# A change to a kernel

A Trainium2 kernel in raw Bass. Each change is traced through the code before it is run; then its result is given, and at the end why.

## The inputs

From the reference program:

~~~python
D_MODEL = 1024
BATCH = 1
SEQ = 512
DEPTH = 2
GRID_W = 64
CTX_LEN = 256
N_MIXERS = 2
N_A_LAYERS = (DEPTH + 1) // 2
N_B_LAYERS = DEPTH // 2
CHUNK = 64
EPS = 1e-6
N_MOD = 6
A_HEADS = 8
A_DK = D_MODEL // 16
A_DV = D_MODEL // 8
A_PROJ = 2 * A_HEADS * A_DK + 2 * A_HEADS * A_DV + 4 * A_HEADS
CONV_W = 5
B_HEADS = 8
B_DK = D_MODEL // B_HEADS
B_DV = D_MODEL // B_HEADS
B_PROJ = 2 * B_HEADS * B_DK + 2 * B_HEADS * B_DV
ROPE_BASE = 10000.0
N_EXPERTS = 16
EXPERT_FF = D_MODEL
CAPACITY_FACTOR = 2
DEPTH_2 = 1
MIX_WIDTH = D_MODEL
DA_HEADS = 4
DA_QK_DIM = 64
DA_V_DIM = 2 * DA_QK_DIM
DA_WIDTH = DA_HEADS * DA_V_DIM
GLA_HEADS = 4
GLA_V_DIM = 64
GLA_K_DIM = GLA_V_DIM // 2
GLA_WIDTH = GLA_HEADS * GLA_V_DIM
GLA_GATE_RANK = 16
GLA_GATE_NORM = 16.0
GLA_CHUNK = 64
POOL_WINDOWS = (2, 4, 8, 16)
POOL_GROUPS = 4
POOL_WIDTH = MIX_WIDTH - DA_WIDTH - GLA_WIDTH
POOL_GROUP_DIM = POOL_WIDTH // POOL_GROUPS
DA_Q_COLS = DA_HEADS * 2 * DA_QK_DIM
DA_V_COLS = DA_WIDTH
def setup_inputs(seed=0):
    out = dict(first_inputs(seed))
    for name, value in second_inputs(seed + 1).items():
        if name != "x":
            out[name + "_2"] = value
    return out
def setup_inputs(seed=0):
    import zlib
    import numpy as np
    out = dict(_drawn_inputs(seed))
    spreads = {}
    factors = {'norm_mix_g': 4.553,
     'norm_ffn_g': 4.888,
     'mlstm_conv_b': 8.0,
     'mlstm_igate_b': 8.0,
     'mlstm_head_norm_g': 5.833,
     'ret_group_norm_g': 8.0,
     'lambda_vecs_2': 5.166,
     'gla_gate_b_2': 5.596}
    for name, (base, spread) in spreads.items():
        noise = np.random.default_rng([zlib.crc32(name.encode()), seed]).standard_normal(out[name].shape)
        drawn = base * np.exp(spread * noise) if base else spread * noise
        out[name] = jnp.asarray(drawn.astype(out[name].dtype))
    for name, factor in factors.items():
        out[name] = (out[name] * factor).astype(out[name].dtype)
    return out
~~~

## The kernel

This version passes the check below. Parts that the changes do not touch are left out, as marked.

~~~python
from contextlib import ExitStack
import numpy as np
import concourse.bass as bass
from concourse import mybir
F32 = mybir.dt.float32
U32 = mybir.dt.uint32
ACT = mybir.ActivationFunctionType
ALU = mybir.AluOpType
AX_X = mybir.AxisListType.X
P = 128
D = 1024
KT = D // P
LAT, CTX = 512, 256
# ... lines 14 to 22 left out
EXPERTS = 16
CAP_LAT, CAP_CTX = 2 * LAT // EXPERTS, 2 * CTX // EXPERTS
GROUP = 32
# ... lines 26 to 65 left out
    def __init__(self, eng, sem, at=0):
        self.eng, self.sem, self.at = eng, sem, at
# ... lines 68 to 79 left out
        self.mod = sb("mod", [P, DEPTH, 2, N_MOD * KT, 1])
# ... lines 81 to 87 left out
        at = VEC_AT[name]
        return self.vec[:, at:at + n, 0]
def square_sums(ctx, nc, K, name, parts, ready, sq=None, pairs=False):
    if sq is None:
        sq = ctx.enter_context(nc.sbuf_tensor(f"{name}_sq", [P, 2, TOK], F32))
    def squares(act, sig, c=None):
        if pairs:
            which = [u for u in ((2 * c - 2, 2 * c - 1) if c < len(parts) // 2 - 1 else range(2 * c - 2, 2 * c + 2)) if u >= 0]
        else:
            which = range(len(parts))
        for u in which:
            k, a, b = parts[u]
            ready(act, sig, u)
            if u >= 2:
                act.wait_ge(sig["sq_summed"], u - 1)
            act.activation(sq[:, u % 2, a:b], K.x[:, k, a:b], ACT.Square).then_inc(sig["sq_squared"], 1)
    def sums(pool, sig):
        step = Steps(pool, sig["sq_summed"])
# ... lines 106 to 116 left out
        self.first = [0]
        for w, _, _ in layers:
# ... lines 119 to 123 left out
        self.sig = Signals(nc, name)
        self.landed = [self.sig[f"landed_{s}"] for s in range(self.SLOTS)]
        self.at = 0
        self.asked = 0
    def place(self, g):
        layer = max(n for n in range(len(self.layers)) if self.first[n] <= g)
        return layer, g - self.first[layer]
# ... lines 131 to 133 left out
        _, kt, cols = self.layers[self.at]
# ... lines 135 to 143 left out
    def wait(self, eng, c):
        g = self.first[self.at] + c
        eng.wait_ge(self.landed[g % self.SLOTS], 16 * (g // self.SLOTS + 1))
# ... lines 147 to 154 left out
        self.K, self.dram, self.sig, self.parts = K, dram, sig, parts
        self.w = sb("ada_w", [P, KT, D])
        self.row = sb("ada_row", [P, D // 4])
        self.ps, self.ps_t = pb("ada_ps", [P, 512]), pb("ada_pst", [P, 512])
    def products(self, pe, n, landed):
        sig = self.sig
# ... lines 161 to 175 left out
        sig, K = self.sig, self.K
        layer, part = self.parts[n]
        dve.wait_ge(sig["ada_turned"], n + 1)
        turned = self.ps_t[:, 0:2 * P].rearrange("p (b c r) -> p c b r", b=2, c=4)
        at = VEC_AT["ada_b"] + layer * 48 + part * KT
# ... lines 181 to 195 left out
    def __init__(self, nc, ctx, K, dram, sig, name, parts, room=None, rooms=None):
        sb = lambda n, s: ctx.enter_context(nc.sbuf_tensor(f"{name}_{n}", s, F32))
        self.K, self.dram, self.sig, self.parts = K, dram, sig, parts
        self.rooms = rooms or [(sb("ada_w", [P, 2, D])[:] if room is None else room).rearrange("p q (c n) -> p q c n", c=4)]
        self.row = sb("ada_row", [P, D // 4])
        self.bank = bank = ctx.enter_context(nc.psum_tensor(f"{name}_ada_ps", [P, 512], F32))
        self.ps, self.ps_t = bank[:, 0:256], bank[:, 256:512]
# ... lines 203 to 206 left out
        layer, part = self.parts[m // self.PIECES]
# ... lines 208 to 211 left out
        sig = self.sig
# ... lines 213 to 234 left out
        self.K, self.dram, self.sig, self.rooms = K, dram, Signals(nc, "late"), (sixth, last)
# ... lines 236 to 242 left out
        self.row, self.ps, self.ps_t = row, bank[:, 0:256], bank[:, 256:512]
    def tensor(self, pe):
        sig = self.sig
# ... lines 246 to 258 left out
        dve.tensor_copy(self.row[:], self.ps).then_inc(self.sig["row"], 1)
    def finish(self, dve):
        K = self.K
        dve.wait_ge(self.sig["turned"], 1)
        turned = self.ps_t.rearrange("p (b c r) -> p c b r", b=2, c=4)
# ... lines 264 to 267 left out
def first_stage(nc, K, dram, prefetch):
    sig = Signals(nc, "first")
    with ExitStack() as ctx:
        mods = Modulations(nc, ctx, K, dram, sig, "mod0", [(0, 1)])
        ps_q = ctx.enter_context(nc.psum_tensor("first_psq", [P, 1024], F32))
        ps_c = ctx.enter_context(nc.psum_tensor("first_psc", [P, 512], F32))
# ... lines 274 to 328 left out
def seven(nc, K, dram, name, feed, rhs, sums, evacuate, make=True, by_token=False, mods=(), room=None, on_scalar=None,
          after=None, beside=None, limit=None, norm=None):
    _, kt, cols = feed.layers[feed.at]
    pair = by_token or cols == P
    half, hk = rhs.shape[2] // 2, kt // 2
    width = cols if pair else cols // 2
    groups = feed.chunks() // (2 if pair else 1)
    per = half // P if by_token else 1
    items = [(g, t) for g in range(groups) for t in range(per)]
    N = width if by_token else half
    sig = Signals(nc, name)
# ... lines 340 to 355 left out
    with ExitStack() as ctx:
        S = ctx.enter_context(nc.sbuf_tensor(f"{name}_s", [P, 2, 3, hk, width], F32))
        keep = ctx.enter_context(nc.sbuf_tensor(f"{name}_keep", [P, 4, N], F32))
        first, fifth, U, V = (keep[:, n] for n in range(4))
        ps = ctx.enter_context(nc.psum_tensor(f"{name}_ps", [P, 7, 512], F32))
        side = SideModulations(nc, ctx, K, dram, sig, name, mods, room) if mods else None
        bank = lambda c, n: ps[:, 6 if n == 3 else 3 * (c % 2) + n, 0:N]
# ... lines 363 to 532 left out
    for room, n, half in rooms:
# ... lines 534 to 554 left out
    def __init__(self, K, segments, gain, shift, given=False, late=None):
        self.K, self.segments, self.gain, self.shift, self.given, self.late = K, segments, gain, shift, given, late
        self.tiles = segments[-1][1] // P
    def begin(self, nc, ctx, sig, name, ps, columns):
        self.sig, self.ps, self.columns = sig, ps, columns
# ... lines 560 to 562 left out
    def wait(self, eng, k):
        eng.wait_ge(self.sig["normed"], k + 1)
    def tensor(self, pe):
        K, sig = self.K, self.sig
# ... lines 567 to 577 left out
        K, sig = self.K, self.sig
# ... lines 579 to 593 left out
        K, sig, n = self.K, self.sig, self.tiles
# ... lines 595 to 614 left out
        self.K, self.once = K, once
    def begin(self, nc, ctx, sig, name, ps, columns):
        self.sig, self.ps = sig, ps
# ... lines 618 to 620 left out
    def wait(self, eng, k):
        eng.wait_ge(self.sig["normed"], k + 1)
# ... lines 623 to 628 left out
        K, sig = self.K, self.sig
# ... lines 630 to 634 left out
        K, sig = self.K, self.sig
# ... lines 636 to 651 left out
def modulated_norm(K, layer, part, segments, given=False, late=None):
    return Norm(K, segments, lambda r, k: K.gain[:, layer, part, r, k, :],
                lambda r, k: K.mod[:, layer, r, 3 * part * KT + k, :], given, late)
def sums_beside(ctx, nc, K, name, width):
    squares, sums = square_sums(ctx, nc, K, name, [(k, 0, width) for k in range(KT)],
                                lambda eng, sig, u: eng.wait_ge(sig["c12" if u % 2 == 0 else "c21"], u // 2 + 1), pairs=True)
    return {"scalar": squares, "gpsimd": sums}
def add_gated(K, layer, part):
    def evacuate(dve, step, n, a, b, psum, extra):
        cuts = [a] + [LAT] * (a < LAT < b) + [b]
        for a0, b0 in zip(cuts, cuts[1:]):
            gate = K.mod[:, layer, int(a0 >= LAT), (3 * part + 2) * KT + n, :]
            xv = K.x[:, n, a0:b0]
# ... lines 665 to 681 left out
GATE, UP, DOWN = 0, 1, 2
def route(nc, K, dram, layer, nt, streams, router, router_landed, sorting, sorting_landed, ids, shift_rows, first_gather,
# ... lines 684 to 686 left out
    sig = Signals(nc, name)
    with ExitStack() as ctx:
# ... lines 689 to 696 left out
        R = first_row[-1]
        G = sum(n for _, n in copies) // 2
# ... lines 699 to 702 left out
        place = sb("place", [R, 2 * 8])
# ... lines 704 to 712 left out
        turned = [ps[:, 0:G * EXPERTS].rearrange("p (g e) -> p g e", e=EXPERTS) for ps in (ps_l, ps_c)]
        offsets = ps_l[:, 96:96 + EXPERTS * len(streams)].rearrange("p (r e) -> p r e", e=EXPERTS)
        columns = ps_c[:, 0:nt]
# ... lines 716 to 721 left out
        units = [(tt, half) for tt in range(nt) for half in range(2)]
        with nc.Block(no_gpsimd_drain=True) as block:
# ... lines 724 to 731 left out
            def _(pe):
# ... lines 733 to 754 left out
                def turn_h(u):
                    tt, half = units[u]
                    pe.wait_ge(sig["gained"], 4 * half + 4)
# ... lines 758 to 771 left out
                for r in range(len(streams)):
                    for k in range(KT):
                        q, half = k // 2, k % 2
# ... lines 775 to 777 left out
                for n in range(2):
# ... lines 779 to 781 left out
                    mm.then_inc(sig["turned"], 1)
# ... lines 783 to 806 left out
            def _(pool):
                pool.wait_ge(sig["h_stored"], 16 * nt)
                pool.wait_ge(sig["ids"], len(streams))
                first_gather(pool)
            @block.vector
            def _(dve):
# ... lines 813 to 821 left out
                dve.tensor_copy(offset[:, 0:len(streams)], offset_ps).then_inc(sig["offset_out"], 1)
# ... lines 823 to 861 left out
                dve.tensor_tensor(lists[:, 0], spread(place), mine, ALU.mult).then_inc(sig["lists"], 1)
                dve.tensor_tensor(lists[:, 1], spread(best), mine, ALU.mult).then_inc(sig["lists"], 1)
                dve.wait_ge(sig["turned"], 1)
# ... lines 865 to 869 left out
                dve.tensor_copy(ids["place"][:, :, :, 0], turned[0])
                dve.wait_ge(sig["turned"], 2)
# ... lines 872 to 874 left out
    parts, at = [], 0
# ... lines 876 to 879 left out
class Experts:
    BESIDE = (((), (0, 1, 2), (3, 4, 11), (5, 6, 12)), ((0, 1, 2, 3, 4, 5, 6, 18), (10,), (11,), (12,)))
    def __init__(self, nc, K, dram, layer, room, slots):
        self.layer, self.room, self.SLOTS, self.dram = layer, room, slots, dram
        self.sig = Signals(nc, f"moe{layer}")
# ... lines 885 to 899 left out
        self.first_chunk = {what: 4 * n for n, what in enumerate(order)}
# ... lines 901 to 903 left out
    def home(self, n):
        at = self.slot(n)
        return self.homes[at] if at < self.SLOTS else self.guests[at - self.SLOTS]
    def wait(self, pe, n):
        pe.wait_ge(self.landed[self.slot(n)], 16 if n < self.AHEAD else 16 * ((n - self.AHEAD) // self.SLOTS + 2))
# ... lines 909 to 926 left out
def experts_stage(nc, K, dram, layer, segments, W):
    nt = LT if len(segments) == 1 else TT
    both = nt == TT
    ns = CAP_LAT + (CAP_CTX if both else 0)
    G = ns // GROUP
    name = f"moe{layer}"
    streams = [(0, LT, 0, CAP_LAT)] + ([(LT, TT, CAP_LAT, ns)] if both else [])
    h_rows = dram[f"h_rows{layer}"]
    QUARTER = D // 4
    LAST, LATE = EXPERTS - 1, EXPERTS - 2
    first_chunk = W.first_chunk
    used_up = lambda e, part: first_chunk[e, part] + 4
    with ExitStack() as ctx:
# ... lines 940 to 942 left out
        place = sb("place", [P, G, EXPERTS, 1])
        for n in range(len(W.homes), W.SLOTS):
            W.homes.append(sb(f"slot_{n}", [P, 2, D])[:])
        sig = W.sig
# ... lines 947 to 960 left out
        with ExitStack() as sub:
            sbs = lambda n, s: sub.enter_context(nc.sbuf_tensor(f"{name}_{n}", s, F32))
            xs = sbs("xs", [P, 2, G, QUARTER])
            silu, hid, hid_t = sbs("silu", [P, G, QUARTER]), sbs("hid", [P, G, QUARTER]), sbs("hid_t", [P, G, QUARTER])
            y = sbs("y", [P, G, QUARTER]) if both else None
            count = sbs("count", [P, LAT])
            alone_y = (tail[:, G * QUARTER:3 * G * QUARTER].rearrange("p (a g n) -> p a g n", a=2, g=G) if both else
                       sbs("alone_y", [P, 2, G, QUARTER]))
            last_y = alone_y[:, LAST % 2]
            onehot = sbs("onehot", [P, 2, G, LAT])
            sq = W.room[:, 0:4 * D].rearrange("p (n t) -> p n t", t=LAT)
# ... lines 972 to 975 left out
            kept_sums = sbs("kept_sums", [P, len(streams) * P])
            acc_tok = K.h[:].rearrange("p k t -> p (k t)")[:, 0:nt * D].rearrange("p (t c) -> p t c", c=D)
            lat_ps = lambda part: ps[:, 2 * part]
            ctx_ps = lambda part: ps[:, 2 * part + 1, 0:QUARTER]
            def group_ps(part, g):
                return ps[:, 2 * part, g * QUARTER:(g + 1) * QUARTER] if g < 2 else ctx_ps(part)
            def product(pe, e, part, chunks=range(4), groups=range(G)):
                for c in chunks:
                    n = first_chunk[e, part] + c
                    W.wait(pe, n)
                    weights = W.home(n)
                    if len(weights.shape) == 3:
                        weights = weights.rearrange("p m (q c) -> p m q c", q=4)
                    for m in range(2):
                        k = 2 * c + m
                        for g in groups:
                            turned = hid_t[:, g] if part == DOWN else xs[:, e % 2, g]
                            for q in range(4):
                                mm = pe.matmul(group_ps(part, g)[32 * q:32 * q + 32], turned[:, k * GROUP:(k + 1) * GROUP],
                                               weights[:, m, q],
                                               start=(k == 0 and g != 1), stop=(k == KT - 1), skip_group_check=True)
# ... lines 997 to 1009 stand in the diff
                    sp.dma_start(count[:], dram["count"]).then_inc(sig["count"], 16)
                    for n in range(W.AHEAD, len(W.source)):
                        last_user = n - W.AHEAD if n < W.AHEAD + W.SLOTS else n - W.SLOTS
                        sp.wait_ge(sig["w_used"], last_user + 1)
                        W.load(sp, n)
                @block.gpsimd
                def _(pool):
                    def add_up(e):
# ... lines 1018 to 1020 left out
                        if e >= 1:
                            pool.wait_ge(sig["added"], 16 * G * e)
                        acc = dram[f"acc{layer}"]
                        for g in range(G):
                            pool.indirect_dma_start(out=acc, out_offset=bass.IndirectOffsetOnAxis(rows_id[:, g, e:e + 1], 0),
                                                    in_=y[:, g], in_offset=None, compute_op=ALU.add).then_inc(sig["added"], 16)
                    for e in range(LAST):
                        pool.wait_ge(sig["xs"], G + e)
                        gather(pool, e + 1)
                        if both and e >= 1:
                            add_up(e - 1)
                @block.tensor
                def _(pe):
                    def add_alone(e, batch):
                        at = ROUND * ALONE.index(e) + batch[0] // 4
                        if at >= 1:
                            pe.wait_ge(sig["alone_summed"], 4 * at)
                        if both:
                            for u in batch:
                                r, dt = units[u]
                                t0, t1, _, _ = streams[r]
                                for tt in range(t0, t1):
# ... lines 1043 to 1074 stand in the diff
                        pe.wait_ge(sig["xs"], g + 1)
                        product(pe, 0, GATE, groups=(g,))
                    for e in range(LAST):
                        if e >= 1:
                            pe.wait_ge(sig["hid"], e)
                        product(pe, e, UP)
                        if not both and e >= 1:
                            pe.wait_ge(sig["onehot"], G * e)
                            pe.wait_ge(sig["y"], e)
                            add_alone(e - 1, batches[0])
                        pe.wait_ge(sig["xs"], G + e + 1)
                        pe.wait_ge(sig["silu"], e + 1)
                        product(pe, e + 1, GATE)
                        if not both and e >= 1:
                            add_alone(e - 1, batches[1])
                        pe.wait_ge(sig["hid_t"], e + 1)
                        if e >= 1:
# ... lines 1092 to 1118 stand in the diff
                    mm.then_inc(sig["sums_turned"], 1)
                @block.scalar
                def _(act):
                    def gate(e):
                        act.wait_ge(sig["w_used"], used_up(e, GATE))
                        if e >= 1:
                            act.wait_ge(sig["hid"], e)
                        ins = act.activation(silu[:, 0:2].rearrange("p g c -> p (g c)"), lat_ps(GATE), ACT.Silu)
                        if both:
                            ins = act.activation(silu[:, 2], ctx_ps(GATE), ACT.Silu)
                        ins.then_inc(sig["silu"], 1)
                    gate(0)
                    for e in range(LAST):
                        gate(e + 1)
                        if not both:
                            act.wait_ge(sig["w_used"], used_up(e, DOWN))
                            act.activation(alone_y[:, e % 2].rearrange("p g c -> p (g c)"), lat_ps(DOWN),
                                           ACT.Copy).then_inc(sig["y"], 1)
                    if both:
# ... lines 1138 to 1153 stand in the diff
                        ins = act.activation(kept_sums[0:rows, r * P:(r + 1) * P], ps[0:rows, 7, r * P:(r + 1) * P], ACT.Copy)
                    ins.then_inc(sig["sums_kept"], 1)
                    act.wait_ge(sig["sums_turned"], 1)
                    act.activation(K.total[:, 0:nt, 0], sums_by_token[:, :, 0], ACT.Sqrt, bias=K.col("eps"),
                                   scale=1.0 / D).then_inc(sig["root"], 1)
                @block.vector
                def _(dve):
                    def fill_onehot(e):
# ... lines 1162 to 1172 stand in the diff
                        if batch[0] == 0 and at:
# ... lines 1174 to 1180 stand in the diff
                    def turn_first():
                        for g in range(G):
                            dve.wait_ge(sig[f"first_rows_{g}"], 16)
                            shift_and_wait(rows[:, g], shift_rows[:, g // 2])
                            dve.transpose(xs[:, 0, g], rows[:, g]).then_inc(sig["xs"], 1)
                    def turn_rows(e):
                        dve.wait_ge(sig["gathered"], 16 * G * e)
                        shift_and_wait(rows[:, 0:2], shift_rows[:, 0:1].to_broadcast([P, 2, QUARTER]))
                        if both:
                            shift_and_wait(rows[:, 2], shift_rows[:, 1])
                        if e >= 2:
                            dve.wait_ge(sig["w_used"], used_up(e - 2, UP))
# ... lines 1193 to 1196 left out
                    if not both:
                        dve.wait_ge(sig["weigh"], 1)
                        dve.tensor_tensor(weigh[:, :, 1], K.cols("final_g", KT), K.cols("final_g", KT),
                                          ALU.mult).then_inc(sig["weigh"], 1)
                    dve.wait_ge(sig["count"], 16)
                    dve.memset(kept_sums[:], 0.0).then_inc(sig["kept_clear"], 1)
                    if both:
                        fill_onehot(LATE)
                        fill_onehot(LAST)
# ... lines 1206 to 1211 stand in the diff
                                                silu[:, 0:2].rearrange("p g c -> p (g c)"), lat_ps(UP), ALU.mult)
                        if both:
                            ins = dve.tensor_tensor(hid[:, 2], silu[:, 2], ctx_ps(UP), ALU.mult)
                        ins.then_inc(sig["hid"], 1)
                        dve.wait_ge(sig["hid"], e + 1)
# ... lines 1217 to 1225 stand in the diff
                            dve.wait_ge(sig["w_used"], used_up(e, DOWN))
                            dve.tensor_copy(alone_y[:, 0, 0:2].rearrange("p g c -> p (g c)"), lat_ps(DOWN))
                            dve.tensor_copy(alone_y[:, 0, 2], ctx_ps(DOWN)).then_inc(sig["y"], 1)
                        elif e < LATE:
                            dve.wait_ge(sig["w_used"], used_up(e, DOWN))
                            if e >= 1:
                                dve.wait_ge(sig["added"], 16 * G * e)
                            for g in range(G):
# ... lines 1234 to 1249 stand in the diff
                    dve.reciprocal(K.total[:, 0:nt, 0], K.total[:, 0:nt, 0])
        sig.release()
ORDER = ([4, 5, 0, 1, 2, 3], [5, 4, 3, 2, 1, 0])
def in_sequence(t, d, seg):
    rows = slice(32 * d, 32 * d + HEADS)
    if d == 0:
        return t[rows, CTX:TOK] if seg == 0 else t[rows, 0:CTX]
    return t[rows, TOK - 1:CTX - 1:-1] if seg == 0 else t[rows, CTX - 1::-1]
def mlstm_gates(nc, ctx, K, dram, w, landed, gate_rows, gate_tok, v, chunks):
    R = 32 + HEADS
    sb = lambda n, s: ctx.enter_context(nc.sbuf_tensor(f"gates_{n}", s, F32))
    E = chunks["E"]
    ig, fg, ya, yb, yc, lf, zero = (E[0:R, n // 2, n % 2] for n in range(7))
    weights = chunks["W"][1][0:R]
    top_in, decay = sb("top_in", [R, TT]), sb("decay", [R, TT])
    ps = ctx.enter_context(nc.psum_tensor("gates_ps", [P, 1024], F32))
    ps_t = ctx.enter_context(nc.psum_tensor("gates_pst", [P, 2, 512], F32))
    turned = [ps_t[:, n, 0:m * TT * R].rearrange("p (u r) -> p u r", r=R) for n, m in ((0, 2), (1, 1))]
# ... lines 1268 to 1276 left out
    def turn(pe, sig):
# ... lines 1278 to 1281 left out
        mm.then_inc(sig["turned"], 1)
# ... lines 1283 to 1290 left out
    def chain(dve, step, sig):
# ... lines 1292 to 1303 left out
        F, g, G = ya, yb, yc
# ... lines 1305 to 1326 left out
    def keep_turned(dve, sig):
        dve.wait_ge(sig["turned"], 1)
        dve.tensor_copy(gate_tok[:, 0:2 * TT], turned[0])
        dve.tensor_copy(gate_tok[:, 2 * TT:3 * TT], turned[1])
    def store(pool, sig):
        pool.wait_ge(sig["m_exp"], 1)
        for d in range(2):
            rows, to = slice(32 * d, 32 * d + HEADS), slice(d * HEADS, (d + 1) * HEADS)
            pool.dma_start(dram["top_scratch"][to], gate_rows[rows, 1]).then_inc(sig["stored"], 16)
            pool.dma_start(dram["weight_scratch"][to], weights[rows, 0]).then_inc(sig["stored"], 16)
# ... lines 1337 to 1347 left out
def mlstm_values(nc, K, dram, feed, qk, v, o, gate_rows, gate_tok, gate_w, gate_w_landed, chunks, o_slots):
    _, kt, cols = feed.layers[feed.at]
    pairs = feed.chunks() * TT // 2
    BUFFERS = 3
    sig = Signals(nc, "v")
# ... lines 1353 to 1357 left out
    with ExitStack() as ctx:
# ... lines 1359 to 1361 left out
        ps = ctx.enter_context(nc.psum_tensor("v_ps", [P, 3, 512], F32))
        product = lambda u: ps[:, u % BUFFERS].rearrange("p (m n) -> p m n", m=2)
        with nc.Block() as block:
            @block.sync
            def _(sp):
# ... lines 1367 to 1375 left out
                sp.wait_ge(sig["turned"], 1)
# ... lines 1377 to 1385 left out
            def _(pe):
                gates["logits"](pe, sig)
                for u in range(pairs):
                    c, m = divmod(2 * u, TT)
                    feed.wait(pe, c)
# ... lines 1391 to 1404 left out
            def _(act):
                gates["exponential"](act, sig)
                for u in range(pairs):
                    c, m = divmod(2 * u, TT)
                    act.wait_ge(sig["pair_done"], u + 1)
                    act.activation(v[:, m:m + 2, 2 * c:2 * c + 2, 0:DV], product(u).rearrange("p m (h c) -> p m h c", h=2),
                                   ACT.Copy).then_inc(sig["psum_free"], 1)
# ... lines 1412 to 1436 left out
def convolve(K, qk, conv, dve, sig, c, before=0):
# ... lines 1438 to 1461 left out
    sig = chunks["sig"]
# ... lines 1463 to 1474 left out
    sig, E = chunks["sig"], chunks["E"]
    act.wait_ge(sig["masked"], h + 1)
    for t in tiles:
        at = slice(t * P, (t + 1) * P)
# ... lines 1479 to 1481 left out
def scale_q(dve, chunks, qk, p):
    sig, W = chunks["sig"], chunks["W"]
# ... lines 1484 to 1487 left out
def mlstm_attention(nc, K, dram, qk, v, o, gate_room, gate_tok, feed, o_slots, chunks):
    sig, E, W, decay = (chunks[n] for n in ("sig", "E", "W", "decay"))
# ... lines 1490 to 1492 left out
    place = [[ORDER[d].index(t) for t in range(TT)] for d in range(2)]
    with ExitStack() as ctx:
        sb = lambda n, s: ctx.enter_context(nc.sbuf_tensor(f"mlstm_{n}", s, F32))
        room = feed.slots[:, 2:4].rearrange("p s n -> p (s n)")
# ... lines 1497 to 1506 left out
        half = lambda h: slice(A_DK * (h % 2), A_DK * (h % 2 + 1))
        unit = lambda h, q: 3 * h + q
# ... lines 1509 to 1520 left out
        with nc.Block() as block:
# ... lines 1522 to 1537 left out
            def _(pe):
# ... lines 1539 to 1571 left out
                def o_piece(u):
# ... lines 1573 to 1579 left out
                    for k in range(4 * part, 4 * part + 4):
                        mm = pe.matmul(ps_g[:, 0:TOK // 2], w[:, k], K.h[:, k, a:a + TOK // 2], start=(k == 0), stop=(k == KT - 1),
                                       skip_group_check=True)
# ... lines 1583 to 1587 left out
                def outs(h, q):
# ... lines 1589 to 1601 left out
                    for b in range(2):
                        t = 2 * q + b
                        for d in range(2):
                            if q < 2 and h + 1 < HEADS and 2 * b + d < 3:
                                score(h + 1, 3 * q + 2 * b + d)
                            if place[d][t]:
                                mm = pe.matmul(out(n)[:, b, d], W[p % 2][half(h), d, tile(t)],
                                               state[half(h), p % 2, d, place[d][t] - 1], start=False, stop=True,
                                               skip_group_check=True)
# ... lines 1611 to 1645 left out
            def _(act):
# ... lines 1647 to 1652 left out
                def squares(h, tiles):
                    act.wait_ge(sig["normed"], unit(h, 3))
                    for t in tiles:
                        if h:
                            act.wait_ge(sig["squared"], TT * (h - 1) + t + 1)
                        act.activation(K.sumsq[:, tile(t)], y[h][:, t], ACT.Square, accum_out=ss[:, h, t:t + 1]
                                       ).then_inc(sig["squared"], 1)
# ... lines 1660 to 1673 left out
                EARLY, LATE, ALL = range(3), range(3, TT), range(TT)
# ... lines 1675 to 1807 left out
MLSTM_ROOMS = (3 * TOK, KT * (TOK + 6), TT * HEADS * (DV + 1), KT * TOK, Feed.SLOTS * KT * CHUNK_COLS)
def mlstm_layer(nc, K, dram, W):
    with ExitStack() as ctx:
# ... lines 1811 to 1824 left out
        with ExitStack() as sub:
            sbs = lambda n, s: sub.enter_context(nc.sbuf_tensor(f"mlstm_{n}", s, F32))
# ... lines 1827 to 1892 left out
        xv = x[:, 4 * u:4 * u + 4, 0:LAT]
# ... lines 1894 to 1926 left out
RETENTION_ROOMS = (HEADS * LAT, TT * D, HEADS * LAT, HEADS * TOK, Feed.SLOTS * KT * CHUNK_COLS)
# ... lines 1928 to 1949 left out
        places, at = [], 0
# ... lines 1951 to 1954 left out
        later, sooner, once, ctx_f, near_x, _, sq, rstd, ctx_x = places
# ... lines 1956 to 1995 left out
        sig = rsig
# ... lines 1997 to 2177 left out
    N, W, NB = LAT // C, GLA_HEADS * GLA_DV, 5 * P
    units = [(h, i) for h in range(H) for i in (range(LT) if h < H - 1 else reversed(range(LT)))]
# ... lines 2180 to 2190 left out
        ps = ctx.enter_context(nc.psum_tensor("hym_ps", [P, 8, 512], F32))
# ... lines 2192 to 2688 left out
    def add(dve, step, n, a, b, psum, extra):
        xv = K.x[:, n, a:b]
        if extra is not None:
            step(dve.tensor_tensor(xv, xv, extra, ALU.add))
        return dve.tensor_tensor(xv, xv, psum, ALU.add)
# ... lines 2694 to 2700 left out
        sig = Signals(nc, "hym")
# ... lines 2702 to 2717 left out
        product = ctx.enter_context(nc.sbuf_tensor("ff_product", [P, 4, LAT // 2], F32))
        first, others = silu_behind(ff, LAT)
# ... lines 2720 to 2745 left out
        K = Kept(nc, ctx)
# ... lines 2747 to 2767 left out
    where = np.where(p[:, None] < 64, (t // 64)[None, :], (t % 64)[None, :]).astype(f)
# ... lines 2769 to 2802 left out
    row = np.arange(96)
# ... lines 2804 to 2824 left out
    two = lambda v: np.concatenate([v.reshape(64, 1)] * 2, 0)
# ... lines 2826 to 2846 left out
    for layer in range(DEPTH):
# ... lines 2848 to 2880 left out
    for layer in range(DEPTH):
# ... lines 2882 to 2891 left out
~~~

## The check

Each version is built for the chip and then run in the instruction-level simulator with its race detector on. The run must end, and the outputs must be finite and agree with the reference within bounds. A version can fail by a data race, a semaphore race, a deadlock, NaN or inf, wrong values, a read of memory that it has not written, or a refusal by the build. The simulator fills memory that was never written with NaN and refuses most reads of bytes that still belong to an earlier tile.

## Change 1, to the kernel above

~~~diff
--- before.py
+++ after.py
@@ -997,13 +997,19 @@
                     if groups[-1] == G - 1:
                         mm.then_inc(sig["w_used"], 1)
             units = [(r, dt) for r in range(len(streams)) for j in range(2) for dt in range(j, KT, 2)]
-            BANKS, DOWN_BANKS = 7, (2 * DOWN, 2 * DOWN + 1)
-            bank = lambda u: (6 + u) % BANKS
+            at_end = [unit for unit in units if unit[0] == 1] + [(0, 4 * half + d) for half in range(2) for d in (1, 3, 0, 2)]
+            end_banks = ((3, 6, 0, 1, 5, 3, 6, 0) + (1, 5, 3, 6, 4, 0, 1, 5)) if both else (0, 1, 3, 5, 6, 4, 0, 1)
+            half_bank = (2 * DOWN, 2 * UP)
+            ctx_units = range(0, len(at_end) - KT)
+            ctx_batches = [ctx_units[b:b + 4] for b in range(0, len(ctx_units), 4)]
+            half_units = [range(len(ctx_units) + 4 * half, len(ctx_units) + 4 * half + 4) for half in range(2)]
             room = lambda u: ((6, 7, 0, 1) if both else (1, 3, 5, 6))[u % 4]
             ALONE = (LATE,) if both else tuple(range(LAST))
             ROUND = len(units) // 4
             batches = [range(b, b + 4) for b in range(0, len(units), 4)]
-            span = lambda u: (streams[units[u][0]][1] - streams[units[u][0]][0]) * P
+            tiles = lambda r: streams[r][1] - streams[r][0]
+            span = lambda u: tiles(units[u][0]) * P
+            end_span = lambda u: tiles(at_end[u][0]) * P
             with nc.Block() as block:
                 @block.sync
                 def _(sp):
@@ -1043,32 +1049,68 @@
                                     pe.matmul(ps[:, room(u), (tt - t0) * P:(tt - t0 + 1) * P],
                                               acc_tok[:, tt, dt * P:(dt + 1) * P], K.ident[:], start=(tt == t0), stop=False,
                                               skip_group_check=True)
-                        spread_result(batch, alone_y[:, e % 2], e % 2, room, not both, "alone_turned")
-                    def spread_result(batch, result, which, place, begin, done):
-                        r = units[batch[0]][0]
-                        groups = range(streams[r][2] // GROUP, streams[r][3] // GROUP)
-                        for g in groups:
-                            for u in batch:
-                                dt = units[u][1]
+                        for g in range(G):
+                            of_g = [u for u in batch if streams[units[u][0]][2] <= g * GROUP < streams[units[u][0]][3]]
+                            for u in of_g:
+                                r, dt = units[u]
                                 quad = slice(32 * (dt // 2), 32 * (dt // 2) + 32)
-                                mm = pe.matmul(ps[:, place(u), 0:span(u)], result[quad, g, (dt % 2) * P:(dt % 2 + 1) * P],
-                                               onehot[quad, which, g, 0:span(u)], start=(begin and g == groups[0]),
-                                               stop=(g == groups[-1]), skip_group_check=True)
-                                if g == groups[-1]:
-                                    mm.then_inc(sig[done], 1)
-                    def add_last(batch):
+                                last = g == streams[r][3] // GROUP - 1
+                                mm = pe.matmul(ps[:, room(u), 0:span(u)], alone_y[quad, e % 2, g, (dt % 2) * P:(dt % 2 + 1) * P],
+                                               onehot[quad, e % 2, g, 0:span(u)], start=(not both and g == 0), stop=last,
+                                               skip_group_check=True)
+                                if last:
+                                    mm.then_inc(sig["alone_turned"], 1)
+                    def last_half(half, chunks):
+                        for c in chunks:
+                            n = first_chunk[LAST, DOWN] + c
+                            W.wait(pe, n)
+                            weights = W.home(n)
+                            if len(weights.shape) == 3:
+                                weights = weights.rearrange("p m (q c) -> p m q c", q=4)
+                            for m in range(2):
+                                k = 2 * c + m
+                                for g in range(2):
+                                    for q in range(2):
+                                        quad = 32 * (2 * g + q)
+                                        mm = pe.matmul(ps[quad:quad + 32, half_bank[half], 0:QUARTER],
+                                                       hid_t[:, g, k * GROUP:(k + 1) * GROUP], weights[:, m, 2 * half + q],
+                                                       start=(k == 0), stop=(k == KT - 1), skip_group_check=True)
+                        if chunks[-1] == 3:
+                            mm.then_inc(sig["last_half"], 1)
+                    def bank_is_free(u):
+                        users = [v for v in range(u) if end_banks[v] == end_banks[u]]
+                        if users:
+                            pe.wait_ge(sig["summed"], users[-1] + 1)
+                    def spread_context(batch):
                         for u in batch:
-                            if u >= BANKS:
-                                pe.wait_ge(sig["summed"], u - BANKS + 1)
-                        spread_result(batch, last_y, LAST % 2, bank, True, "turned")
+                            bank_is_free(u)
+                        for u in batch:
+                            dt = at_end[u][1]
+                            quad = slice(32 * (dt // 2), 32 * (dt // 2) + 32)
+                            pe.matmul(ps[:, end_banks[u], 0:end_span(u)], last_y[quad, 2, (dt % 2) * P:(dt % 2 + 1) * P],
+                                      onehot[quad, LAST % 2, 2, 0:end_span(u)], start=True, stop=True,
+                                      skip_group_check=True).then_inc(sig["turned"], 1)
+                    def spread_half(half):
+                        for u in half_units[half]:
+                            bank_is_free(u)
+                        of = {at_end[u][1] - 4 * half: u for u in half_units[half]}
+                        for last, turn in enumerate((((0, 0), (2, 0), (1, 1), (3, 1)), ((1, 0), (3, 0), (0, 1), (2, 1)))):
+                            for d, g in turn:
+                                quad = slice(32 * (2 * g + d // 2), 32 * (2 * g + d // 2) + 32)
+                                mm = pe.matmul(ps[:, end_banks[of[d]], 0:LAT], last_y[quad, half, (d % 2) * P:(d % 2 + 1) * P],
+                                               onehot[quad, LAST % 2, g, 0:LAT], start=(last == 0), stop=(last == 1),
+                                               skip_group_check=True)
+                                if last:
+                                    mm.then_inc(sig["turned"], 1)
                     def token_sums(batch):
                         for u in batch:
-                            r, dt = units[u]
-                            t0, t1, _, _ = streams[r]
+                            r, dt = at_end[u]
                             pe.wait_ge(sig["squared"], u + 1)
-                            for q in range(t1 - t0):
+                            for q in range(tiles(r)):
+                                first = min(v for v in range(len(at_end)) if q < tiles(at_end[v][0]))
+                                final = max(v for v in range(len(at_end)) if at_end[v][0] == r)
                                 mm = pe.matmul(ps[32 * q:32 * q + 32, 7, r * P:(r + 1) * P], weigh[:, dt],
-                                               sq[:, u % 8, q * P:(q + 1) * P], start=(u == 0), stop=(dt == KT - 1),
+                                               sq[:, u % 8, q * P:(q + 1) * P], start=(u == first), stop=(u == final),
                                                skip_group_check=True)
                             mm.then_inc(sig["sq_summed"], 1)
                     for g in range(G):
@@ -1092,27 +1134,49 @@
                             pe.wait_ge(sig["y"], e)
                         product(pe, e, DOWN)
                     pe.wait_ge(sig["hid"], LAST)
-                    product(pe, LAST, UP)
+                    product(pe, LAST, UP, range(4) if both else range(1))
                     if both:
                         pe.wait_ge(sig["sum_landed"], 16)
                     pe.wait_ge(sig["onehot"], G * (2 if both else LAST))
                     pe.wait_ge(sig["y"], LAST)
                     pe.wait_ge(sig["silu"], EXPERTS)
                     add_alone(LATE, batches[0])
+                    if not both:
+                        product(pe, LAST, UP, range(1, 4))
+                        add_alone(LATE, batches[1])
                     pe.wait_ge(sig["hid_t"], EXPERTS)
-                    for c in range(4):
-                        product(pe, LAST, DOWN, range(c, c + 1))
-                        if c + 1 < len(batches):
-                            add_alone(LATE, batches[c + 1])
-                    pe.wait_ge(sig["onehot"], G * (2 if both else EXPERTS))
-                    pe.wait_ge(sig["alone_summed"], len(units) * len(ALONE))
-                    pe.wait_ge(sig["last_y"], len(streams))
-                    add_last(batches[0])
-                    add_last(batches[1])
-                    for b, batch in enumerate(batches):
-                        token_sums(batch)
-                        if b + 2 < len(batches):
-                            add_last(batches[b + 2])
+                    if both:
+                        product(pe, LAST, DOWN, groups=(2,))
+                        add_alone(LATE, batches[1])
+                        last_half(0, range(0, 2))
+                        add_alone(LATE, batches[2])
+                        last_half(0, range(2, 3))
+                        add_alone(LATE, batches[3])
+                        last_half(0, range(3, 4))
+                        last_half(1, range(0, 1))
+                        pe.wait_ge(sig["alone_summed"], len(units) * len(ALONE))
+                        pe.wait_ge(sig["last_ctx"], 1)
+                        spread_context(ctx_batches[0])
+                        last_half(1, range(1, 2))
+                        spread_context(ctx_batches[1])
+                        last_half(1, range(2, 3))
+                        pe.wait_ge(sig["last_lat"], 1)
+                        spread_half(0)
+                        token_sums(ctx_batches[0])
+                        last_half(1, range(3, 4))
+                        token_sums(ctx_batches[1])
+                    else:
+                        last_half(0, range(4))
+                        last_half(1, range(0, 2))
+                        pe.wait_ge(sig["onehot"], G * EXPERTS)
+                        pe.wait_ge(sig["alone_summed"], len(units) * len(ALONE))
+                        pe.wait_ge(sig["last_lat"], 1)
+                        spread_half(0)
+                        last_half(1, range(2, 4))
+                    pe.wait_ge(sig["last_lat"], 2)
+                    spread_half(1)
+                    for half in range(2):
+                        token_sums(half_units[half])
                     pe.wait_ge(sig["sums_kept"], 1)
                     for r in range(len(streams)):
                         mm = pe.transpose(ps[:, 6, r * P:(r + 1) * P], kept_sums[:, r * P:(r + 1) * P], K.ident[:])
@@ -1138,16 +1202,25 @@
                         act.wait_ge(sig["added"], 16 * G * LATE)
                         act.dma_start(acc_tok, dram[f"acc{layer}"].rearrange("(t p a) c -> p t (a c)", p=P, a=4)
                                       ).then_inc(sig["sum_landed"], 16)
-                    act.wait_ge(sig["w_used"], used_up(LAST, DOWN))
-                    act.activation(last_y[:, 0:2].rearrange("p g c -> p (g c)"), lat_ps(DOWN), ACT.Copy).then_inc(sig["last_y"], 1)
-                    for u, (r, dt) in enumerate(units):
-                        t0, t1, _, _ = streams[r]
-                        act.wait_ge(sig["summed"], u + 1)
-                        if u >= 8:
-                            act.wait_ge(sig["sq_summed"], u - 7)
-                        act.activation(sq[:, u % 8, 0:span(u)], K.x[:, dt, t0 * P:t1 * P], ACT.Square).then_inc(sig["squared"], 1)
                     act.activation(table[:], K.col("eps"), ACT.Sqrt)
-                    act.wait_ge(sig["sq_summed"], len(units))
+                    def keep_half(half):
+                        act.wait_ge(sig["last_half"], half + 1)
+                        act.activation(last_y[:, half], ps[:, half_bank[half], 0:QUARTER], ACT.Copy).then_inc(sig["last_lat"], 1)
+                    def squares(batch):
+                        for u in batch:
+                            r, dt = at_end[u]
+                            t0, t1, _, _ = streams[r]
+                            act.wait_ge(sig["summed"], u + 1)
+                            if u >= 8:
+                                act.wait_ge(sig["sq_summed"], u - 7)
+                            act.activation(sq[:, u % 8, 0:end_span(u)], K.x[:, dt, t0 * P:t1 * P], ACT.Square
+                                           ).then_inc(sig["squared"], 1)
+                    keep_half(0)
+                    squares(ctx_units)
+                    keep_half(1)
+                    for half in range(2):
+                        squares(half_units[half])
+                    act.wait_ge(sig["sq_summed"], len(at_end))
                     act.wait_ge(sig["kept_clear"], 1)
                     for r, (t0, t1, _, _) in enumerate(streams):
                         rows = 32 * (t1 - t0)
@@ -1162,11 +1235,10 @@
                         for g in range(G):
                             dve.tensor_scalar(onehot[:, e % 2, g], count[:], place[:, g, e, :], gates[:, g, e, :], ALU.is_equal,
                                               ALU.mult).then_inc(sig["onehot"], 1)
-                    def add(u, where):
-                        r, dt = units[u]
+                    def add(r, dt, where):
                         t0, t1, _, _ = streams[r]
                         xv = K.x[:, dt, t0 * P:t1 * P]
-                        return dve.scalar_tensor_tensor(xv, ps[:, where, 0:span(u)], K.mod[:, layer, r, 5 * KT + dt, :], xv,
+                        return dve.scalar_tensor_tensor(xv, ps[:, where, 0:tiles(r) * P], K.mod[:, layer, r, 5 * KT + dt, :], xv,
                                                         ALU.mult, ALU.add)
                     def add_alone(e, batch):
                         at = len(units) * ALONE.index(e)
@@ -1174,7 +1246,7 @@
                             dve.wait_ge(sig["alone_summed"], at)
                         for u in batch:
                             dve.wait_ge(sig["alone_turned"], at + u + 1)
-                            add(u, room(u)).then_inc(sig["alone_summed"], 1)
+                            add(*units[u], room(u)).then_inc(sig["alone_summed"], 1)
                     step = Steps(dve, sig["shifted"])
                     def shift_and_wait(to, by):
                         step(dve.tensor_tensor(to, to, by, ALU.add))
@@ -1206,6 +1278,9 @@
                     for e in range(EXPERTS):
                         if e < LAST:
                             turn_rows(e + 1)
+                        elif not both:
+                            add_alone(LATE, batches[0])
+                            fill_onehot(LAST)
                         dve.wait_ge(sig["w_used"], used_up(e, UP))
                         dve.wait_ge(sig["silu"], e + 1)
                         ins = dve.tensor_tensor(hid[:, 0:2].rearrange("p g c -> p (g c)"),
@@ -1217,9 +1292,10 @@
                         dve.transpose(hid_t[:].rearrange("p g c -> p (g c)"),
                                       hid[:].rearrange("p g c -> p (g c)")).then_inc(sig["hid_t"], 1)
                         if not both:
-                            if e >= 1:
+                            if 1 <= e < LAST:
                                 add_alone(e - 1, batches[0])
-                            fill_onehot(e)
+                            if e < LAST:
+                                fill_onehot(e)
                             if e >= 1:
                                 add_alone(e - 1, batches[1])
                         elif e == LATE:
@@ -1234,16 +1310,15 @@
                                 ins = dve.tensor_scalar(y[:, g], group_ps(DOWN, g), gates[:, g, e, :], None, ALU.mult)
                             ins.then_inc(sig["y"], 1)
                     if both:
-                        for batch in batches:
+                        add_alone(LATE, batches[0])
+                        dve.wait_ge(sig["w_used"], used_up(LAST, DOWN))
+                        dve.tensor_copy(last_y[:, 2], ctx_ps(DOWN)).then_inc(sig["last_ctx"], 1)
+                        for batch in batches[1:]:
                             add_alone(LATE, batch)
-                    if both:
-                        dve.wait_ge(sig["w_used"], used_up(LAST, DOWN))
-                        dve.tensor_copy(last_y[:, 2], ctx_ps(DOWN)).then_inc(sig["last_y"], 1)
-                    for u in range(len(units)):
+                    dve.wait_ge(sig["alone_summed"], len(units) * len(ALONE))
+                    for u, (r, dt) in enumerate(at_end):
                         dve.wait_ge(sig["turned"], u + 1)
-                        if u == 0:
-                            dve.wait_ge(sig["alone_summed"], len(units) * len(ALONE))
-                        add(u, bank(u)).then_inc(sig["summed"], 1)
+                        add(r, dt, end_banks[u]).then_inc(sig["summed"], 1)
                     dve.wait_ge(sig["root"], 1)
                     if not both:
                         dve.tensor_copy(K.total[:, 0:nt, 1], sums_by_token[:, :, 1])
~~~

### Trace

1. Hunks in order.
 - Hunk 1 adds `at_end`, `end_banks`, `half_bank = (2 * DOWN, 2 * UP)` = (4, 2), `ctx_units`, `half_units`, `tiles` and `end_span`.
 - Hunk 2 (PE helpers): `spread_result` inlined into `add_alone`. `last_half`, `bank_is_free`, `spread_context` and `spread_half` are new, and `token_sums` gets new start and stop flags. Banks 0 to 7 are touched.
 - Hunk 3 (PE order): UP of LAST is split when not `both`, DOWN is computed in halves, and there are waits on `last_ctx` and `last_lat`.
 - Hunk 4 (ACT): `keep_half`, `squares` in batches, the Sqrt table touch moved earlier.
 - Hunks 5 and 6 (DVE): `add(r, dt, where)` and its caller.
 - Hunks 7 and 8 (DVE, not `both`): `add_alone(LATE, batches[0])` and `fill_onehot(LAST)` move before the hid of LAST.
 - Hunk 9 (DVE tail): `last_ctx` copy after the first batch, final adds over `at_end`.

2. Tables, for `both` (G=3). `at_end` is ctx dt 0,2,4,6,1,3,5,7 (u 0..7), then lat 1,3,0,2 (8..11) and 5,7,4,6 (12..15). `end_banks` has 16 entries. For the other case there are 8 units and 8 entries, and `ctx_units` is empty. `range(0, 0)` makes no batch, and `ctx_batches` is indexed only under `both`, so nothing indexes an empty list.

3. Is the half product laid out as its readers expect? `quad = 32 * (2 * g + q)` with `weights[:, m, 2 * half + q]` puts columns 512·half+256·q of group g in quadrant 2g+q. The reader uses `32 * (2 * g + d // 2)` and `(d % 2) * P`, so dt=4·half+d matches. Half 1, d=3, g=1 gives quadrant 3, columns 128..255, and the weight's q=3 quarter. The old code read group g's onehot in all four quadrants, so its rows are replicated. Each (g, q) owns a quadrant, so `start=(k == 0)` clears only its own written bits; the Trainium skill's PSUM page gives the zero region as bank by written quadrants. The layout agrees.

4. Are banks 4, 5 and 2 free when DOWN of LAST begins? Bank 4 and, with `both`, bank 5 were read for LATE before `sig["y"]` reached 15, and `pe.wait_ge(sig["y"], LAST)` stands ahead. Bank 2 is read by the hid of LAST, and `pe.wait_ge(sig["hid_t"], EXPERTS)` follows that. All three are ordered.

5. Context path. `product(pe, LAST, DOWN, groups=(2,))` has groups[-1]=G-1, so `w_used` rises four times. DVE, after its first `add_alone`, waits for that count, copies bank 5 and raises `last_ctx`. PE's batch 1 needs alone_summed≥4, given by the DVE batch issued before the `w_used` wait; batches 2 and 3 need 8 and 12. No cycle appears.

6. Reuse of end banks, `both`.
 - u0..3 take 3,6,0,1: bank 3 was released by `hid_t`, the rest by alone_summed≥16.
 - u4 takes 5, after `last_ctx`; u5,6,7 take 3,6,0 and wait summed≥1,2,3.
 - u8..11 take 1,5,3,6 and wait 4,5,6,7.
 - u12 takes 4, read by `keep_half(0)` before last_lat≥1; u13..15 take 0,1,5 and wait 8,9,10.
 
 Not `both`: 0,1,3,5, then 6,4,0,1 with waits 1 and 2 on the last two. GATE's bank 0 was released by silu≥16. Every reuse has a wait.

7. Does `turned` rise in u order? The last turn of `spread_half` runs d = 1,3,0,2, which is u8,9,10,11. PE matmuls complete in program order by the TensorE page, so DVE's `turned >= u + 1` names the right bank.

8. Could ACT, PE and DVE stall on each other? ACT: `keep_half(0)`, squares 0..7, `keep_half(1)`, squares 8..15. Squares 0..7 need summed≥8, whose u7 is spread before `last_lat` is waited on. PE's `token_sums(ctx_batches[0])` needs squared≥4, and then chunk 3 raises `last_half` to 2. Square u=8 needs sq_summed≥1, already given. Square u=15 needs 8, from the ctx batches. The order is acyclic.

9. Not `both`, e=15. PE's `add_alone(14, batches[0])` has at=28 and needs alone_summed≥112; DVE supplied 14·8=112. DVE adds to 116, fills onehot slot 1 (expert 13's readers were consumed by DVE at e=14), then waits for UP. PE issues UP chunks 1..3, then the second batch at 116. DVE finishes to 120. Onehot reaches 32, equal to `G * EXPERTS`. No stall.

10. Removed waits. `last_half` never raises `w_used`, so without `both` it stops before DOWN of LAST. The old waits on that count are gone or under `both`. Loads wait only up to n-SLOTS, provided these chunks are the final ones; the order list is left out.

11. Bank 7 flags. u=0 starts quadrants 0 and 1, clearing the whole bank's bits there. u=8 starts quadrants 2 and 3, and in quadrants 0 and 1 finds columns 0..127 clear, so it overwrites. Finals are 7 and 15. The alone sums in bank 7 were consumed by alone_summed≥16. Sums come out right.

12. Does `sq = W.room[:, 0:4 * D]` overlap live weights? With `both`, ACT squares ctx units while `last_half(1, ...)` still reads chunks 1..3, and no wait separates them. The old square followed all DOWN work. Whether slots of `W.room` hold those chunks depends on `slot`, `AHEAD` and `homes`, which are left out, so this cannot be settled. Without `both`, squares follow `keep_half(1)` and are safe. Likewise `tail` is defined in left-out lines, though alone_y's first half is already written there during LATE.

13. Row tiles. In `spread_half`, bank of d=1 is written from quadrant 2, then two matmuls later from quadrant 0 with no wait. The PSUM page warns that different row tiles must not access one bank at the same time. The order cycles through row tiles 0,1,2,3, so quadrant 0's second matmul follows its first, which started only slightly before quadrant 2's first. On silicon the tails could overlap. The PSUM page says MATMULs start and complete in program order, so the accumulated values follow queue order. This is a possible bank conflict, not a certain one.

14. Weighing. Semaphore counts, bank reuse, layout and written bits all close. Two possible faults remain: the row-tile overlap of step 13 and the unseen aliasing of step 12, both of the race kind and neither shown by the printed lines. The riskiest new access is the reuse of banks in `spread_half`, closed against DVE by `pe.wait_ge(sig["summed"], users[-1] + 1)`. The forecast is a pass, with a data race as the main alternative.

Verdict before the run: it passes the check (chance of passing: 69 in 100).

### Result

The version failed with a data race.

~~~text
PsumBankConflict: PSUM bank conflict (core 0): PE WRITE(moe0_ps) and the earlier PE WRITE(moe0_ps) both use PSUM bank 1, partitions 0-31, and nothing orders them: the earlier instruction is PE instruction #6105 and engine PE is only synchronized with PE instructions through #6093. PSUM collision: two Tensor Engine matmuls from different row tiles (stationary operands at SBUF partitions 64 and 0, tiling mode 32x128) write the same PSUM bank quadrant (partitions 0-127 and 0-127) without ordering. The PE array runs different row tiles of one tiling mode concurrently; on trn2 this is NRT error 1004 (PSUM_COLLISION) at 4 or more fp32 columns per matmul and silently wrong sums at 1-2 columns.
Prior Instruction I-9490 :  PE Matmult out=[dt.float32@moe0_ps_set+512:[[4096, 128], [1, 512]]] in=[dt.float32@moe0_onehot_set+198656:[[3072, 32], [1, 512]], dt.float32@room0_set+1885824:[[29024, 32], [1, 128]]] start_tensor_calc=True stop_tensor_calc=False tile_size=(32, 128) tile_position=(64, 0) 
Current Instruction I-9492 :  PE Matmult out=[dt.float32@moe0_ps_set+512:[[4096, 128], [1, 512]]] in=[dt.float32@moe0_onehot_set+1536:[[3072, 32], [1, 512]], dt.float32@room0_set+28288:[[29024, 32], [1, 128]]] start_tensor_calc=False stop_tensor_calc=True tile_size=(32, 128) tile_position=(0, 0)  update:S[moe0_turned]++1
~~~

## Trying a fix

Step 13 found it. In `spread_half(0)` with `both`, d=1 has bank 1: #6105 starts it from partition 64, and the current matmul, the second turn's first, adds from partition 0. Nothing orders them. PE must wait for the first turn to complete before the second, in either half.

~~~diff
--- before.py
+++ after.py
@@ -1096,4 +1096,6 @@
                         of = {at_end[u][1] - 4 * half: u for u in half_units[half]}
                         for last, turn in enumerate((((0, 0), (2, 0), (1, 1), (3, 1)), ((1, 0), (3, 0), (0, 1), (2, 1)))):
+                            if last:
+                                pe.wait_ge(sig["half_begun"], half + 1)
                             for d, g in turn:
                                 quad = slice(32 * (2 * g + d // 2), 32 * (2 * g + d // 2) + 32)
@@ -1103,4 +1105,6 @@
                                 if last:
                                     mm.then_inc(sig["turned"], 1)
+                            if not last:
+                                mm.then_inc(sig["half_begun"], 1)
                     def token_sums(batch):
                         for u in batch:
~~~

The fourth matmul of each first turn raises a new signal, and matmuls complete in program order, so the wait orders all four banks before their second row tile writes. The signal reaches 1 and 2, and each wait follows its own increment in PE order, so no cycle arises. One more semaphore is needed. The remaining risk is step 12: context squares may overlap live weights in `W.room`, which the first fault could have hidden. Chance of passing: 76 in 100.

The patched version passed the check.

The run confirms that ordering the turns removes the bank conflict and that no other fault shows in the check, the `W.room` overlap included; the patched version was not run on a chip. The patch cures the fault. It gives up the overlap between the two turns in each half, and asks slightly more than needed: `d=1` reopens first but was opened third, and the wait is for the fourth matmul.

## Why change 1 failed

The rule is the PSUM page's: different row tiles must not access one bank at the same time, and software must synchronize them. Queue order alone is not that synchronization. A chip would be harmed: the page measured error 1004 at 4 or more columns, and these write 512.

Before the change, `spread_result` took `quad` from `dt` alone, so all groups of one unit shared a row tile.

The trace in hindsight. Step 13 found the place and then let it go as "a possible bank conflict, not a certain one". It leaned on matmuls starting and completing in program order, which does not keep two row tiles from overlapping: the TensorE page shows tiles in distinct row groups starting about 4 ns apart.

It also argued from quadrant 0's first matmul, which is `d=0` and goes to another bank.

All four `d` change row tile: 0 to 64, 64 to 0, 32 to 96 and 96 to 32.

Step 14 then said neither race was "shown by the printed lines", though both turns and `end_banks` are printed.

The patch leaves the accesses that step 12 suspected as they were. Whether `sq` overlaps live weights rests on left-out lines, and the run reported nothing there. The counts in steps 6 and 9 hold.

To carry over. When a change lets matmuls from different row tiles of one tiling mode write one PSUM bank quadrant, whether they accumulate or not, look for an explicit drain, or a wait that makes the first complete before the second, directly or through another engine; program order on TensorE does not order such row tiles.
